# A change to a kernel

A Trainium2 kernel in raw Bass. Each change is traced through the code before it is run; then its result is given, and at the end why.

## The inputs

From the reference program:

~~~python
D_MODEL = 1024
BATCH = 1
SEQ = 256
DEPTH = 2
HEAD_DIM = 64
MOBA_HEADS = 8
MOBA_BLOCK = 256
MOBA_TOPK = 3
SB_HEADS = 8
MLA_HEADS = 8
MLA_Q_LORA = 256
MLA_KV_LORA = 128
MLA_NOPE = 64
MLA_ROPE = 32
MLA_V = 64
MLA_QK = MLA_NOPE + MLA_ROPE
ROPE_THETA = 500000.0
PARTIAL_ROT = HEAD_DIM // 4
Q_BLOCK = 128
D_FF = 2816
N_BRANCH = 3
BRANCH_W = 512
N_SUB = 3
EPS = 1e-6
MOBA_W = MOBA_HEADS * HEAD_DIM
SB_W = SB_HEADS * HEAD_DIM
SPLIT_1 = 3 * MOBA_W
SPLIT_2 = SPLIT_1 + 3 * SB_W
SPLIT_3 = SPLIT_2 + MLA_Q_LORA
SPLIT_4 = SPLIT_3 + MLA_KV_LORA
SPLIT_5 = SPLIT_4 + MLA_ROPE
N_IN = SPLIT_5 + N_BRANCH * D_MODEL
ROPE_THETA_2 = 10000.0
NORM_EPS = 1e-6
BIG = 1e9
NSA_HEADS = 8
NSA_KV_GROUPS = 2
NSA_HEADS_PER_GROUP = NSA_HEADS // NSA_KV_GROUPS
CMP_BLOCK = 32
CMP_STRIDE = 16
CMP_HIDDEN = 256
SLC_BLOCK = 64
SLC_TOPK = 16
WINDOW = 512
NSA_WIDTH = NSA_HEADS * HEAD_DIM
NSA_KV_WIDTH = NSA_KV_GROUPS * HEAD_DIM
DIFF_HEADS = 4
DIFF_QK_WIDTH = DIFF_HEADS * 2 * HEAD_DIM
def setup_inputs(seed=0):
    out = dict(first_inputs(seed))
    for name, value in second_inputs(seed + 1).items():
        if name != "x":
            out[name + "_2"] = value
    return out
def setup_inputs(seed=0):
    import zlib
    import numpy as np
    out = dict(_drawn_inputs(seed))
    spreads = {}
    factors = {'mla_q_norm': 4.281,
     'cmp_pos_k_2': 25.289,
     'cmp_k_w2_2': 2.675,
     'cmp_pos_v_2': 5.178,
     'diff_lq1_2': 4.712,
     'diff_lk1_2': 8.0,
     'diff_lq2_2': 3.483,
     'diff_lk2_2': 8.0,
     'diff_subln_2': 4.208,
     'sgu_norm_2': 8.0,
     'b_merge_2': 8.0,
     'sgu_b_2': 3.443,
     'ffn_norm_2': 2.92}
    for name, (base, spread) in spreads.items():
        noise = np.random.default_rng([zlib.crc32(name.encode()), seed]).standard_normal(out[name].shape)
        drawn = base * np.exp(spread * noise) if base else spread * noise
        out[name] = __import__('jax').numpy.asarray(drawn.astype(out[name].dtype))
    for name, factor in factors.items():
        out[name] = (out[name] * factor).astype(out[name].dtype)
    return out
~~~

## The kernel

This version passes the check below. Parts that the changes do not touch are left out, as marked.

~~~python
import math
from collections import Counter
from contextlib import ExitStack, contextmanager
import numpy as np
import concourse.bass as bass
from concourse import mybir
F32 = mybir.dt.float32
F32R = mybir.dt.float32r
I32 = mybir.dt.int32
ALU = mybir.AluOpType
ACT = mybir.ActivationFunctionType
AX = mybir.AxisListType
P = 128
S = 256
D = 1024
KD = D // P
DEPTH = 2
# ... lines 18 to 21 left out
TW = 2048
RING = 3
# ... lines 24 to 26 left out
MLA_QK = MLA_NOPE + MLA_ROPE
C_CMP, N_CMP = 32, (S - 32) // 16 + 1
# ... lines 29 to 34 left out
N_TILES = DEPTH * (B1_TILES + B2_TILES)
ADA_PER_SUB = 24
ADA_UNITS = DEPTH * 3 * ADA_PER_SUB
# ... lines 38 to 44 stand in the diff
N_MATRICES = CONSTS["invf"][0]
BLOCK1 = {}
_at = 0
# ... lines 48 to 98 left out
    "tile_used": 75, "ug_ready": 1, "vq_ready": 1, "vr_ready": 1, "vs_ready": 1, "vsum_ready": 1, "wt_ready":
# ... lines 100 to 106 left out
            "raw_full2": 2, "sil_ready": 2, "tile_used": 6}
# ... lines 108 to 111 left out
        self.eng, self.sems, self.n, self.loops = eng, sems, Counter(), []
# ... lines 113 to 118 left out
    def counts(self, name):
        self.n[name] += 1
        return self.sems[name], UNIT.get(name, 1)
    def next(self, name, k=1):
        self.n[name] += k
        return self.sems[name], self.value(name, self.n[name])
# ... lines 125 to 129 left out
        before = Counter(self.n)
# ... lines 131 to 136 left out
        before = Counter(self.n)
# ... lines 138 to 146 left out
def build(nc, w, ada, xin, cin, posin, const_in, block1_in, par1_in, block2_in, norms2_in, final_in, out):
    ctx = ExitStack()
    with ctx:
        def sb(name, shape, dt=F32):
            return ctx.enter_context(nc.sbuf_tensor(name, [P] + list(shape), dt))
        raw = sb("raw", [RING, TW])
        whi = sb("whi", [RING, TW], F32R)
        wlo = sb("wlo", [RING, TW], F32R)
        x = sb("x", [2, D])
        hx = sb("hx", [2, KD, S], F32R)
        hhi, hlo = hx[:, 0, :, :], hx[:, 1, :, :]
# ... lines 158 to 161 left out
        ff = sb("ff", [4, S])
        adat = sb("adat", [2, D])
        cact = sb("cact", [D])
        merged = sb("merged", [KD, S])
        set_a = sb("set_a", [20, S])
        set_b = sb("set_b", [12, S])
        bufA = sb("bufA", [2, 384])
# ... lines 169 to 171 left out
        tables = sb("tables", [4, S])
        tables2 = sb("tables2", [2, S])
        const = sb("const", [N_CONST])
        blk = sb("blk", [max(N_BLOCK1, N_BLOCK2)])
# ... lines 176 to 182 left out
        modc = sb("modc", [3, 24])
        modf = sb("modf", [3, 24])
# ... lines 185 to 196 left out
        ps = ctx.enter_context(nc.psum_tensor("ps", [P, 8, 512], F32))
        def c(name, rows=P):
            a, b = CONSTS[name]
            return const[0:rows, a:b]
# ... lines 201 to 206 left out
        def p1(layer, name, i=0, n=None):
            a, b = (layer * N_PAR1 + at for at in PAR1[name])
            return par1_all[:, a + i:a + i + n] if n else par1_all[:, a:b]
# ... lines 210 to 213 left out
        h32 = merged
# ... lines 215 to 217 left out
        ALONG = ((0, 0), (0, 1), (1, 0), (1, 1))
        final_row = adat[:, 0, :]
# ... lines 220 to 226 stand in the diff
                 "pj_out", "rope_done", "rot_in0", "rot_in1", "rot_in2", "rot_in3", "rot_kr",
                 "rot_mla0", "rot_mla1", "rot_mla2", "rot_mla3",
# ... lines 229 to 237 left out
        sems = {n: ctx.enter_context(nc.semaphore(n)) for n in names}
        s_load = ctx.enter_context(nc.semaphore("s_load"))
        s_x = ctx.enter_context(nc.semaphore("s_x"))
        s_first = [ctx.enter_context(nc.semaphore(f"s_first{i}")) for i in range(16)]
        s_c = ctx.enter_context(nc.semaphore("s_c"))
        s_idle = ctx.enter_context(nc.semaphore("s_idle"))
        s_const = ctx.enter_context(nc.semaphore("s_const"))
# ... lines 245 to 300 left out
        xb32 = [t[:, :, :].rearrange("p a b -> p (a b)")[:, 0:480] for t in (bufA, bufB)]
        xhi = [smallhi[:, :], yhi[:, 1, :, :].rearrange("p a s -> p (a s)")]
        xlo = [smalllo[:, :], ylo[:, 1, :, :].rearrange("p a s -> p (a s)")]
        hidT = [bufA[:, 1, 128 + 64 * i:192 + 64 * i].rearrange("p (a b) -> p a b", a=2)[:, :, 0:30] for i in range(2)]
        early = adat[:, :, :].rearrange("p a (c s) -> p (a c) s", s=S)
        late = cact[:, :].rearrange("p (c s) -> p c s", s=S)
# ... lines 307 to 318 stand in the diff
                self.q, self.k, self.units, self.scale = q, k, units, scale
                self.turns, self.values, self.pair_units = turns, values, pair_units
# ... lines 321 to 332 left out
                       lambda u: (64 * (u % 2), 64 * (u % 2) + 64), True)
        diff = Instance(q_sb, k_sb, 8, HD ** -0.5, 4, lambda u, kb: vb[:, kb, 128 * u:128 * u + 128], 1,
# ... lines 335 to 352 stand in the diff
                    .then_inc(sems[f"raw_full{j}"], 16)
            def load_ffn(first):
                with sp.Fori(0, NJ) as turn:
                    for j in range(RING):
                        sp.wait_ge(sems["lo_ready"], first + turn * RING + j + 1)
                        load(first + turn * RING + (RING + j), j)
            def load_mixer(first, tiles, beside):
                for k in range(tiles):
                    sp.wait_ge(sems["lo_ready"], first + k + 1)
                    load(first + (k + RING), k % RING)
                    beside(k)
            def exchange(dst, src, heads, half, ready):
                for head in heads:
                    for a, b in ((head, head + half), (head + half, head)):
                        sp.dma_start(dst[a:a + half], src[b:b + half]).then_inc(sems[ready], 16)
            def taken(n):
                sp.wait_ge(*T.nth("pj_out", T.n["pj_out"] + n))
            def beside_block1(k):
# ... lines 371 to 381 left out
                elif k == 23:
                    sp.wait_ge(*T.nth("rope_done", T.n["rope_done"] + 9))
                    sp.dma_start(set_a[64:96, 8:16, :], kr_turned.unsqueeze(1).broadcast_to([32, HEADS, S]))\
                        .then_inc(sems["kr_ready"], 16)
# ... lines 386 to 408 left out
            at = DEPTH * B1_TILES + (DEPTH - 1) * B2_TILES
# ... lines 410 to 414 left out
            for i in range(4):
                t, at = i // 2, slice(i % 2 * 512, i % 2 * 512 + 512)
# ... lines 417 to 420 left out
        def _(pe):
            T = Tally(pe, sems)
            mm = nc.tensor.matmul
            free6 = [None]
            fresh_h = [False]
            def blocks(out_ap, pairs, start=True, stop=True, skip=False):
                last = None
                for i, (sh, sl, mh, ml) in enumerate(pairs):
                    first, end = i == 0, i == len(pairs) - 1
# ... lines 430 to 433 left out
            def tile():
                slot = T.n["lo_ready"] % RING
                pe.wait_ge(*T.next("lo_ready"))
                return slot
# ... lines 438 to 446 left out
            def features(bank, slot, width=256, chunks=2):
                if fresh_h[0]:
                    for k in range(KD):
                        pe.wait_ge(*T.next("h_ready"))
                        for i in range(chunks):
                            col = k * width + i * P
# ... lines 453 to 471 left out
                chunk(bank, slot, 1).then_inc(*T.counts("tile_used"))
# ... lines 473 to 483 left out
                last.then_inc(*T.counts("tile_used"))
# ... lines 485 to 487 left out
            def turn_rows():
                for t in range(2):
                    for c_ in range(2):
                        pe.wait_ge(*T.next("u1_ready" if (t, c_) == (1, 0) else "u_ready"))
                        for m in range(4 * c_, 4 * c_ + 4):
                            at = (m % 2) * S + t * P
# ... lines 494 to 545 left out
            def weigh(ins, u, ready, before=lambda u: None):
# ... lines 547 to 551 left out
                first = ins.pair_units == 2 or u % 4 == 0
                for i in range(2):
                    emit = before(units[i])
                    if emit:
                        emit(o[i])
                        first = False
# ... lines 558 to 628 left out
                last.then_inc(*T.counts("tile_used"))
# ... lines 630 to 633 left out
            def output_projection(gate=None):
# ... lines 635 to 643 left out
                    rows(slot, 0, c_, 1).then_inc(*T.counts("tile_used"))
# ... lines 645 to 649 left out
                for c_ in range(2):
                    slot = tile()
                    rows(slot, 1, c_, 0).then_inc(*T.counts("bank_done"))
                    rows(slot, 1, c_, 1).then_inc(*T.counts("tile_used"))
# ... lines 654 to 656 left out
            def features_wide(bank, slot):
                order = [(i, k) for k in range(KD) for i in range(2)] if fresh_h[0] else \
                    [(i, k) for i in range(2) for k in range(KD)]
                for i, k in order:
                    if fresh_h[0] and i == 0:
                        pe.wait_ge(*T.next("h_ready"))
                    col = k * 256 + i * P
# ... lines 664 to 669 left out
            def gate_up():
                n = T.n["g_chunks"]
                T.n["g_chunks"] += 1
                for bank, summed in ((4, "ga_ready"), (6, "ua_ready")):
                    slot = tile()
                    if n >= 1:
                        pe.wait_ge(*T.nth(summed, n))
                    features_wide(bank, slot).then_inc(*T.counts("tile_used"))
            def down(parity, first=False, end=False, gate=None):
# ... lines 679 to 682 left out
                for c_, t in ((0, 0), (1, 0), (0, 1), (1, 1)):
                        last = blocks(ps[:, 2 * t + c_, :],
                                      [(yhi[:, parity, cc, t * P:(t + 1) * P], ylo[:, parity, cc, t * P:(t + 1) * P],
                                        whi[:, slot, cc * D + c_ * 512:cc * D + (c_ + 1) * 512],
                                        wlo[:, slot, cc * D + c_ * 512:cc * D + (c_ + 1) * 512]) for cc in range(2)],
                                      start=first, stop=end, skip=True)
# ... lines 689 to 696 stand in the diff
                    for parity in (1, 0):
                        gate_up()
                        down(parity)
                gate_up()
                down(1)
                down(0, end=True, gate=gate)
                keep_busy(28, 7)
                turn_rows()
# ... lines 705 to 715 stand in the diff
                    for i in range(4):
                        project("features")
# ... lines 718 to 729 left out
                    features(open_fill(), slot, width=128, chunks=1).then_inc(*T.counts("tile_used"))
# ... lines 731 to 734 left out
                    def beside_sticks(s):
                        if s == 0:
                            slot = tile()
                            bank = open_fill()
                            blocks(ps[0:96, bank, 0:S], [(whi[:, slot, k * 96:(k + 1) * 96],
                                                          wlo[:, slot, k * 96:(k + 1) * 96],
                                                          hhi[:, k, :], hlo[:, k, :]) for k in range(KD)])\
                                .then_inc(*T.counts("tile_used"))
# ... lines 743 to 752 left out
                        elif s == 2:
                            slot = tile()
                            wait_h(3)
                            for i in range(4):
                                bank = open_fill()
                                for j in range(2):
                                    col = (2 * i + j) * MLA_QK
# ... lines 760 to 764 left out
                                last.then_inc(*T.counts("tile_used" if i == 3 else "part_ready"))
                        elif s == 4:
                            slot = tile()
                            for i in range(4):
                                bank = open_fill()
                                for j in range(2):
                                    col = (2 * i + j) * P
# ... lines 772 to 782 left out
                                last.then_inc(*T.counts("tile_used" if t == 1 else "part_ready"))
# ... lines 784 to 815 left out
            for layer in range(DEPTH):
                with T.layer(LAYER2):
# ... lines 818 to 825 left out
                        tokens(open_fill(), slot).then_inc(*T.counts("tile_used"))
                    slot = tile()
                    features(open_fill(), slot, width=128, chunks=1).then_inc(*T.counts("tile_used"))
# ... lines 829 to 846 left out
                            last.then_inc(*T.counts("tile_used"))
# ... lines 848 to 872 left out
                    for h in range(HEADS):
                        a = HD * (h % 2)
                        for t in range(2):
                            col = (h - h % 2 + t) * N_CMP
# ... lines 877 to 964 left out
        def _(act):
# ... lines 966 to 972 left out
                    act.wait_ge(*T.nth("tile_used", k - (RING - 1)))
                A(whi[:, slot, :], raw[:, slot, :], ACT.Copy).then_inc(*T.counts("hi_ready"))
            def split_ahead():
                if T.n["hi_ready"] < T.n["tile_used"] + RING:
                    split_high()
            def tile_done(wait=True):
                split_ahead()
                if wait:
                    act.wait_ge(*T.next("tile_used"))
                else:
                    T.n["tile_used"] += 1
# ... lines 984 to 995 left out
            def use_ln_exp():
                act.preload_act_table_set("natural_log_exp_and_others")
# ... lines 998 to 1011 left out
            def row_root(sums, t, col, dst, ready, after=None):
                act.drain()
                if after:
                    act.wait_ge(*T.next(after))
                A(part[:, col:col + 1], sums[:, t, 1:2], ACT.Ln, bias=part[:, col:col + 1], scale=1.0 / D)
                act.drain()
                A(dst[:, t:t + 1], part[:, col:col + 1], ACT.Exp, scale=-0.5).then_inc(*ready)
            def x_square(t, c_):
                act.wait_ge(*T.next("x_ready"))
# ... lines 1021 to 1027 left out
            def unit_rows(order):
                for t, c_ in order:
                    x_square(t, c_)
                    if (t, c_) == (0, 1):
                        row_root(x_sums, 0, 2, r_x, T.counts("x_rms"))
                row_root(x_sums, 1, 3, r_x, T.counts("x_rms"), "xsq_ready")
                act.drain()
                A(unit_x[:, 1, side(0)], x[:, 1, side(0)], ACT.Copy, scale=r_x[:, 1:2]).then_inc(*T.counts("u1_ready"))
            def sublayer_end(plain, order, dones, midway=None):
# ... lines 1037 to 1043 left out
                for i, (t, c_) in enumerate(order):
                    act.wait_ge(*T.next(dones[i]))
                    result_square(t, c_)
                    if c_ == 1:
                        row_root(r_sums, t, t, r_res, T.counts("gb_rms" if t else "ga_rms"))
# ... lines 1049 to 1058 stand in the diff
                    for dst in (h32, hhi) if m >= HI_BY_SCALAR else (h32,):
                        if shift is None:
                            last = A(dst[:, m, :], src, ACT.Copy, scale=gain[:, m:m + 1])
# ... lines 1062 to 1067 stand in the diff
                A(dst, ps[:, 3, 0:S], ACT.Copy).then_inc(*T.counts("yhi_ready"))
            def exps(ins, u, t0):
                act.wait_ge(*T.next("sm_ready"))
# ... lines 1071 to 1076 left out
            def turned(ins, u, o0):
# ... lines 1078 to 1081 left out
                A(bufC[:, u % 2, :], ps[:, bank, 0:384], ACT.Copy).then_inc(*T.counts("pt_ready"))
# ... lines 1083 to 1097 left out
            def sticks(n, beside, earlier=0):
                r0, o0 = T.n["r_ready"], T.n["o_ready"] + earlier
                for s in range(HEADS + 3):
                    if s < HEADS:
                        split_ahead()
                    if 2 <= s <= HEADS + 1:
# ... lines 1104 to 1107 left out
                        A(bufC[:, u % 2, :], bufA[:, u % 2, :], ACT.Exp).then_inc(*T.counts("w_ready"))
# ... lines 1109 to 1128 left out
            def gate(i, columns, later):
# ... lines 1130 to 1181 left out
            def ffn(plain, more=True):
                def gate_up():
                    tile_done()
                    if T.n["sil_ready"] >= 1:
                        act.wait_ge(*T.nth("gu_free", T.n["sil_ready"]))
                    A(gate_sum, ps[:, 4:6, S:2 * S], ACT.Copy).then_inc(*T.counts("gb_ready"))
                    split_ahead()
                    act.wait_ge(*T.next("ga_ready"))
                    A(gate_sum, gate_sum, ACT.Silu).then_inc(*T.counts("sil_ready"))
                    act.wait_ge(*T.next("tile_used"))
                    A(up_sum, ps[:, 6:8, S:2 * S], ACT.Copy).then_inc(*T.counts("ub_ready"))
                gate_up()
                gate_up()
                tile_done(False)
                with T.loop((NJ - 3) // 2, FFN_BODY):
                    for _ in range(2):
                        gate_up()
                        tile_done(False)
                gate_up()
                use_ln_exp()
                last_tile_done(more)
                T.n["tile_used"] += 1
                last_tile_done(more)
                sublayer_end(plain, ALONG, ("bank_done", "bank_done", "bank_done", "tile_used"))
# ... lines 1206 to 1229 stand in the diff
                        tile_done()
                        take(set_a[:, 2 * i:2 * i + 2, :])
# ... lines 1232 to 1250 left out
                    A(cq_raw[:, 2, :], taken()[:, 0:S], ACT.Copy).then_inc(*T.counts("pj_out"))
# ... lines 1252 to 1254 left out
                    def beside_sticks(s):
                        if s == 0:
# ... lines 1257 to 1259 left out
                            A(kr, ps[64:96, 4 + T.n["pj_out"] % 2, 0:S], ACT.Copy).then_inc(*T.counts("pj_out"))
# ... lines 1261 to 1446 left out
        def _(v):
            T = Tally(v, sems)
            tt, ts, stt = nc.vector.tensor_tensor, nc.vector.tensor_scalar, nc.vector.scalar_tensor_tensor
# ... lines 1450 to 1456 left out
            def split_low():
                slot = T.n["lo_ready"] % RING
                v.wait_ge(*T.next("hi_ready"))
                tt(wlo[:, slot, :], raw[:, slot, :], whi[:, slot, :].bitcast(F32), ALU.subtract)\
                    .then_inc(*T.counts("lo_ready"))
            def tile_done(wait=True):
                if T.n["lo_ready"] < T.n["tile_used"] + RING:
                    split_low()
                if wait:
                    v.wait_ge(*T.next("tile_used"))
                else:
                    T.n["tile_used"] += 1
# ... lines 1469 to 1473 left out
            def shift_scale(layer, s):
                v.drain()
                tt(modf[:, s, 0:16], modc[:, s, 0:16], p1(layer, "ada_b", 24 * s, 16), ALU.add)
                v.drain()
                stt(out=modf[:, s, 8:16], in0=modf[:, s, 8:16], scalar=1.0, in1=p1(layer, "norm_pre", 8 * s, 8),
                    op0=ALU.add, op1=ALU.mult)
                v.drain()
            def gate_of(layer, s, weight):
                v.drain()
                tt(modf[:, s, 16:24], modc[:, s, 16:24], p1(layer, "ada_b", 24 * s + 16, 8), ALU.add)
                v.drain()
                stt(out=modf[:, s, 16:24], in0=modf[:, s, 16:24], scalar=1.0, in1=p1(layer, "norm_post", 8 * s, 8),
                    op0=ALU.add, op1=ALU.mult)
                if weight != 1.0:
                    v.drain()
                    ts(modf[:, s, 16:24], modf[:, s, 16:24], weight, None, ALU.mult)
                v.drain()
# ... lines 1491 to 1497 left out
            def add_result(t, ready):
                v.drain()
                v.wait_ge(*T.next(ready))
                for c_ in range(2):
                    last = stt(out=x[:, t, side(c_)], in0=res[:, t, side(c_)], scalar=r_res[:, t:t + 1],
                               in1=x[:, t, side(c_)], op0=ALU.mult, op1=ALU.add)
                    if (t, c_) != (1, 1):
                        last.then_inc(*T.counts("x_ready"))
            def add_plain(t, c_, done):
                v.wait_ge(*T.next(done))
                last = tt(x[:, t, side(c_)], x[:, t, side(c_)], ps[:, 2 * t + c_, :], ALU.add)
                if (t, c_) != (1, 1):
                    last.then_inc(*T.counts("x_ready"))
            def square_last():
                v.drain()
                last = x[:, 1, side(1)]
                nc.vector.tensor_tensor_reduce(res[:, 1, side(1)], last, last, 1.0, 0.0, ALU.mult, ALU.add,
                                               x_sums[:, 1, 1:2]).then_inc(*T.counts("xsq_ready"))
            def unit_rows():
                for t, c_ in ((0, 0), (0, 1), (1, 1)):
                    if (t, c_) != (0, 1):
                        v.wait_ge(*T.next("x_rms"))
                    ts(unit_x[:, t, side(c_)], x[:, t, side(c_)], r_x[:, t:t + 1], None, ALU.mult)\
                        .then_inc(*T.counts("u_ready"))
# ... lines 1522 to 1524 left out
            def sublayer_end(plain, order, dones):
# ... lines 1526 to 1528 left out
                else:
# ... lines 1530 to 1532 left out
                    for t, c_ in order:
                        gated(t, c_)
                        if c_:
# ... lines 1536 to 1543 stand in the diff
                        v.drain()
                    tt(hlo[:, m, :], h32[:, m, :], hhi[:, m, :].bitcast(F32), ALU.subtract)\
                        .then_inc(*T.counts("h_ready"))
                split_low()
            def new_gain():
                v.nop().then_inc(*T.counts("mods_ready"))
            def new_gate():
                v.nop().then_inc(*T.counts("gcol_ready"))
            def rope(plain, turned, dst, cos, sin, ready):
                v.wait_ge(*T.next(ready))
                tt(turned, turned, sin, ALU.mult)
                tt(plain, plain, cos, ALU.mult)
                v.drain()
                tt(dst, plain, turned, ALU.add).then_inc(*T.counts("rope_done"))
# ... lines 1558 to 1636 left out
            def merge_step(k, n, half, later=False, at=gs, bank=6):
# ... lines 1638 to 1645 left out
                if later:
                    v.wait_ge(*T.next("gt_ready"))
# ... lines 1648 to 1650 left out
                else:
                    stt(out=at, in0=at, scalar=1.0, in1=branch, op0=ALU.add, op1=ALU.mult)
                    v.drain()
                    tt(m, m, at, ALU.add).then_inc(*T.counts("m_free"))
# ... lines 1655 to 1672 left out
            def output_projection(plain, after=lambda: None):
# ... lines 1674 to 1676 left out
                if not plain:
                    take_gate()
                split_low()
                sublayer_end(plain, ACROSS, ("bank_done", "tile_used", "bank_done", "tile_used"))
# ... lines 1681 to 1687 stand in the diff
                    if own is not None:
                        ada_unit(modc[:, 2, own + i:own + i + 1])
                    elif ada_units == 3:
                        ada_unit(adac[:, i:i + 1])
                def ada(step, turn=None, count=ada_units):
                    def units():
# ... lines 1694 to 1696 left out
                        at = 16 + 3 * step if ada_units == 3 else 2 * (step - 2)
                        if turn is not None:
                            at = turn * (2 * ada_units) + at
                        nc.vector.tensor_copy(modulations[:, bass.ds(at, count)], adac[:, 0:count])
                        v.drain()
# ... lines 1702 to 1714 stand in the diff
                    v.wait_ge(*T.next("sil_ready"))
                    tt(a32, gate_sum, up_sum, ALU.mult).then_inc(*T.counts("gu_free"))
                    v.drain()
                    parity = chunk[0] % 2
                    chunk[0] += 1
                    nc.vector.tensor_copy(yhi[:, parity, 0:2, :], a32)
                    v.drain()
# ... lines 1722 to 1728 stand in the diff
                gate_up(own_gate if own_gate is None else own_gate + 3)
                tile_done(False)
                if own_gate is not None:
                    unit(2, own_gate + 3)
                ada(1)
# ... lines 1734 to 1742 left out
                T.n["tile_used"] += 1
# ... lines 1744 to 1753 left out
            for i, quarter in enumerate((0.25, 0.0)):
# ... lines 1755 to 1765 left out
                if i == 0:
                    ts(r, r, math.pi / 2, None, ALU.add)
                else:
                    ts(r, r, c("rsign"), None, ALU.mult)
# ... lines 1770 to 1800 stand in the diff
                    def rope_moba(i):
                        x_ = set_a[:, 2 * i:2 * i + 2, :]
# ... lines 1803 to 1872 left out
                        v.nop().then_inc(sems["block1_over"], 1)
# ... lines 1874 to 1888 left out
                    more = layer < DEPTH - 1
# ... lines 1890 to 1894 left out
                            v.nop().then_inc(sems["mods_ready"], 1)
# ... lines 1896 to 1898 left out
            for layer in range(DEPTH):
                with T.layer(LAYER2):
# ... lines 1901 to 2041 left out
                    tt(set_b[:, 0:4, :], set_b[:, 0:4, :], u_act, ALU.mult).then_inc(*T.counts("gh_pre"))
# ... lines 2043 to 2056 left out
                    v.nop().then_inc(*T.counts("mix_done"))
# ... lines 2058 to 2063 left out
            for t in range(2):
                for c_ in range(2):
                    tt(res[:, t, side(c_)], unit_x[:, t, side(c_)], final_row[:, side(c_)], ALU.mult).then_inc(s_final, 1)
        @block.gpsimd
        def _(g):
            g.memset(idle[:, :].bitcast(F32), 1.0).then_inc(s_idle, 1)
# ... lines 2070 to 2075 stand in the diff
            g.dma_start(tables[:, :, :], block1_in[:, N_BLOCK1:N_BLOCK1 + 4 * S]
                        .rearrange("p (a s) -> p a s", a=4)).then_inc(s_blk1, 16)
            g.dma_start(blk[:, 0:N_BLOCK1], block1_in[:, 0:N_BLOCK1]).then_inc(s_blk1, 16)
            with g.Fori(0, (ADA_UNITS - 16) // 2 - 1) as turn:
                for i in range(2):
                    g.wait_ge(sems["ada_used"], turn * 2 + i + 1)
                    g.dma_start(adat[:, i, :], ada[bass.ds(turn * 2 + (18 + i), 1), :, :]
                                .rearrange("a p n -> p (a n)")).then_inc(sems[f"ada_full{i}"], 16)
            g.wait_ge(sems["block1_over"], 1)
            for l in range(DEPTH):
                if l:
                    g.wait_ge(sems["mix_done"], l)
                g.dma_start(blk[:, 0:N_BLOCK2], block2_in[l]).then_inc(s_blk2, 16)
                g.wait_ge(s_blk2, 16 * (l + 1))
                wt = c2("sgu_wT").rearrange("p (g t) -> p g t", g=4)
                g.affine_select(out=wt, in_=wt, compare_op=ALU.is_ge, fill=0.0, base=0, pattern=[[0, 4], [1, P]],
                                channel_multiplier=-1).then_inc(sems["wt_ready"], 1)
            g.wait_ge(sems["mix_done"], DEPTH)
# ... lines 2094 to 2150 left out
def weight_tiles(inp):
# ... lines 2152 to 2156 left out
    def ffn(wg, wu, wd):
        def down(j):
            put(slab(wd[256 * j:256 * j + 256], 0, D))
        for j in range(NJ):
            put(slab(wg, 256 * j))
            put(slab(wu, 256 * j))
            if j >= 1:
                down(j - 1)
        down(NJ - 1)
# ... lines 2166 to 2190 left out
        last = inp["mix_w_branch"][l, 2]
# ... lines 2192 to 2198 left out
    for l in range(DEPTH):
# ... lines 2200 to 2208 left out
        def gate(b, half, i):
# ... lines 2210 to 2238 left out
def kernel(**inputs):
    from concourse import bacc
    from concourse.bass_utils import run_bass_kernel_spmd
# ... lines 2242 to 2247 stand in the diff
        "q_norm": columns(inp["mla_q_norm"][l]), "kv_norm": columns(inp["mla_kv_norm"][l])}) for l in range(DEPTH)], axis=1)
    block2 = []
    for l in range(DEPTH):
        w2k = inp["cmp_k_w2_2"][l].reshape(2, P, HD).transpose(1, 0, 2)
# ... lines 2252 to 2276 left out
~~~

## The check

Each version is built for the chip and then run in the instruction-level simulator with its race detector on. The run must end, and the outputs must be finite and agree with the reference within bounds. A version can fail by a data race, a semaphore race, a deadlock, NaN or inf, wrong values, a read of memory that it has not written, or a refusal by the build. The simulator fills memory that was never written with NaN and refuses most reads of bytes that still belong to an earlier tile.

## Change 1, to the kernel above

~~~diff
--- before.py
+++ after.py
@@ -38,7 +38,7 @@
 CONSTS = {}
 _at = 0
 for _name, _w in [("ident", 128), ("inv1024", 128), ("negmask", 256), ("cmask", 30), ("cmask01", 30),
-                  ("invf", 1), ("rsign", 1), ("eps", 1), ("lam_init", 4)]:
+                  ("invf", 1), ("rsign", 1), ("eps", 1), ("lam_init", 4), ("ccol", 8)]:
     CONSTS[_name] = (_at, _at + _w)
     _at += _w
 N_CONST = _at
@@ -220,7 +220,7 @@
         ident = c("ident")
         stat = ps[:, 6, :].rearrange("p (c s) -> p c s", c=2)
         names = ["raw_full0", "raw_full1", "raw_full2", "hi_ready", "lo_ready", "tile_used",
-                 "ada_full0", "ada_full1", "ada_used", "c_ready", "block1_over", "gt_ready", "first_used",
+                 "ada_full0", "ada_full1", "ada_used", "c_ready", "block1_over", "gt_ready", "first_used", "first_mods",
                  "x_ready", "sq_ready", "bank_done", "bsq_ready", "ga_rms", "gb_rms", "xsq_ready", "x_rms", "u_ready", "u1_ready", "tr_ready",
                  "gcol_ready", "grow_out", "mods_ready", "stat_ready", "t2_ready", "hh_ready", "h_ready",
                  "sil_ready", "gu_free", "a_ready", "gb_ready", "ga_ready", "ub_ready", "ua_ready",
@@ -307,12 +307,11 @@
         def gates_at(n, half):
             return early[:, 4 * half:4 * half + 4, :] if n == 1 else late if (n, half) == (2, 1) else gs
         cmpl = bufB[:, 0, 0:240]
-        first_ada = [raw[:, 1 + i // 2, (i % 2) * D:(i % 2 + 1) * D] for i in range(4)]
-        first_ada += [t.rearrange("p a s -> p (a s)") for t in
-                      (set_b[:, 0:4, :], set_b[:, 4:8, :], set_b[:, 8:12, :], set_a[:, 16:20, :],
-                       merged[:, 0:4, :], merged[:, 4:8, :], ff[:, :, :])]
-        first_ada += [adat[:, 0, :], adat[:, 1, :]]
-        first_ada += [first_ada[2], first_ada[3], first_ada[4]]
+        first_ada = [t.rearrange("p a s -> p (a s)") for t in
+                     (merged[:, 0:4, :], merged[:, 4:8, :], set_b[:, 0:4, :], set_b[:, 4:8, :], set_b[:, 8:12, :],
+                      ff[:, :, :], set_a[:, 16:20, :])]
+        first_ada += [adat[:, 0, :], adat[:, 1, :], tables[:, :, :].rearrange("p a s -> p (a s)"), blk[:, 0:D]]
+        first_ada += first_ada[2:7]
         class Instance:
             def __init__(self, q, k, units, scale, turns, values, pair_units, rows, double_turn, fused=False,
                          halves=True):
@@ -335,18 +334,18 @@
                         lambda u: (0, 128), False, fused=True)
         @block.sync
         def _(sp):
+            def first(i):
+                sp.dma_start(first_ada[i], ada[i]).then_inc(s_first[i], 16)
+            first(0)
+            first(2)
             sp.dma_start(cact[:, :], cin.partition_broadcast(P)).then_inc(s_c, 16)
-            for i in (0, 3):
-                sp.dma_start(first_ada[i], ada[i]).then_inc(s_first[i], 16)
             sp.dma_start(raw[:, 0, :], w[0]).then_inc(sems["raw_full0"], 16)
-            for i in (6, 9, 12):
-                sp.dma_start(first_ada[i], ada[i]).then_inc(s_first[i], 16)
-            for i in (13, 14, 15):
-                sp.wait_ge(sems["first_used"], i - 10)
-                sp.dma_start(first_ada[i], ada[i]).then_inc(s_first[i], 16)
-            for j, used in ((1, 2), (2, 15)):
-                sp.wait_ge(sems["first_used"], used)
-                sp.dma_start(raw[:, j, :], w[j]).then_inc(sems[f"raw_full{j}"], 16)
+            first(5)
+            sp.dma_start(raw[:, 1, :], w[1]).then_inc(sems["raw_full1"], 16)
+            for i in (11, 12, 13, 14, 15):
+                sp.wait_ge(sems["first_used"], i - 8)
+                first(i)
+            sp.dma_start(raw[:, 2, :], w[2]).then_inc(sems["raw_full2"], 16)
             T = Tally(sp, sems)
             def load(at, j):
                 sp.dma_start(raw[:, j, :], w[bass.ds(at, 1), :, :].rearrange("a p n -> p (a n)"))\
@@ -689,8 +688,47 @@
                         if end and not (t and c_):
                             last.then_inc(*T.counts("bank_done"))
                 last.then_inc(*T.counts("tile_used"))
-            def ffn(gate=None):
-                gate_up()
+            def first_units(b):
+                bank = 2 + b % 2
+                if b >= 2:
+                    pe.wait_ge(sems["first_mods"], b - 1)
+                for q in range(4):
+                    i = 4 * b + q
+                    pe.wait_ge(s_first[i], 16)
+                    for j in range(2):
+                        at = CONSTS["ccol"][0] + 2 * q + j
+                        last = mm(ps[:, bank, :], const[:, at:at + 1].broadcast_to([P, P]), first_ada[i][:, j * 512:(j + 1) * 512],
+                                  start=(q == 0 and j == 0), stop=(q == 3 and j == 1))
+                    last.then_inc(sems["first_used"], 1)
+            def pieces_wide(bank, slot, pieces):
+                for k in pieces:
+                    for i in range(2):
+                        col = k * 256 + i * P
+                        mm(ps[:, bank + i, :].rearrange("p (a s) -> p a s", a=2), whi[:, slot, col:col + P],
+                           hx[:, :, k, :], start=(k == 0), stop=False)
+                        last = mm(ps[:, bank + i, 0:S], wlo[:, slot, col:col + P], hhi[:, k, :],
+                                  start=False, stop=(k == KD - 1))
+                return last
+            def first_gate_up():
+                T.n["g_chunks"] += 1
+                a = tile()
+                pe.wait_ge(*T.next("h_ready", 2))
+                pieces_wide(4, a, (0, 1))
+                first_units(2)
+                pe.wait_ge(*T.next("h_ready", 2))
+                pieces_wide(4, a, (2, 3))
+                b = tile()
+                pieces_wide(6, b, (0, 1, 2, 3))
+                first_units(3)
+                pe.wait_ge(*T.next("h_ready", 2))
+                pieces_wide(4, a, (4, 5))
+                pieces_wide(6, b, (4, 5))
+                pe.wait_ge(*T.next("h_ready", 2))
+                pieces_wide(4, a, (6, 7)).then_inc(*T.counts("tile_used"))
+                pieces_wide(6, b, (6, 7)).then_inc(*T.counts("tile_used"))
+                fresh_h[0] = False
+            def ffn(gate=None, begin=gate_up):
+                begin()
                 gate_up()
                 down(0, first=True)
                 with T.loop((NJ - 3) // 2, FFN_BODY):
@@ -705,11 +743,14 @@
                 keep_busy(8, 2)
             pe.wait_ge(s_const, 16)
             pe.wait_ge(s_idle, 1)
+            pe.wait_ge(sems["c_ready"], 1)
+            first_units(0)
+            first_units(1)
             turn_rows()
             for layer in range(DEPTH):
                 with T.layer(LAYER1):
                     fresh_h[0] = True
-                    ffn(0)
+                    ffn(0, first_gate_up if layer == 0 else gate_up)
                     fresh_h[0] = True
                     free6[0] = None
                     pe.wait_ge(s_blk1, 32)
@@ -1049,10 +1090,8 @@
                     if i == 1 and midway:
                         midway()
                 unit_rows(((0, 0), (0, 1), (1, 0)))
-            def sublayer_begin(gain, shift=None, new_gain=True):
-                if new_gain:
-                    act.wait_ge(*T.next("mods_ready"))
-                for m in range(KD):
+            def pair_begin(gain, shift, b):
+                for m in (2 * b, 2 * b + 1):
                     if m % 2 == 0:
                         act.wait_ge(*T.next("tr_ready"))
                     src = ps[:, H_BANK[m // 2], m % 2 * S:(m % 2 + 1) * S]
@@ -1062,6 +1101,11 @@
                         else:
                             last = A(dst[:, m, :], src, ACT.Identity, scale=gain[:, m:m + 1], bias=shift[:, m:m + 1])
                     last.then_inc(*T.counts("t2_ready"))
+            def sublayer_begin(gain, shift=None, new_gain=True):
+                if new_gain:
+                    act.wait_ge(*T.next("mods_ready"))
+                for b in range(4):
+                    pair_begin(gain, shift, b)
             def pair_taken(dst, n_units):
                 T.n["o_ready"] += n_units
                 act.wait_ge(*T.nth("o_ready", T.n["o_ready"]))
@@ -1206,24 +1250,35 @@
             act.dma_start(pos_in, posin.partition_broadcast(P)).then_inc(s_pos, 16)
             act.dma_start(const[:, N_MATRICES:], const_in[:, N_MATRICES:]).then_inc(s_pos, 16)
             act.dma_start(const[:, 0:N_MATRICES], const_in[:, 0:N_MATRICES]).then_inc(s_const, 16)
-            for i in (1, 2, 4, 5, 7, 8, 10, 11):
+            for i in (1, 3, 4, 6, 7, 8, 9, 10):
                 act.dma_start(first_ada[i], ada[i]).then_inc(s_first[i], 16)
             act.wait_ge(s_pos, 32)
+            A(c("ccol"), c("ccol"), ACT.Silu).then_inc(*T.counts("c_ready"))
             act.wait_ge(s_c, 16)
             A(cact[:, :], cact[:, :], ACT.Silu).then_inc(*T.counts("c_ready"))
-            act.wait_ge(*T.next("ang_ready"))
-            A(tables2[:, :, :], tables2[:, :, :], ACT.Sin).then_inc(*T.counts("tab_ready"))
             use_ln_exp()
             unit_rows(((0, 0), (1, 0), (0, 1)))
             split_high()
             T.n["hi_ready"] += 1
             T.n["raw_full1"] += 1
+            def first_begin():
+                act.wait_ge(*T.next("mods_ready"))
+                for b in range(4):
+                    act.wait_ge(sems["first_mods"], b + 1)
+                    pair_begin(modf[:, 0, 8:16], modf[:, 0, 0:8], b)
+                    if b == 0:
+                        act.wait_ge(sems["ang_ready"], 1)
+                        A(tables2[:, :, :], tables2[:, :, :], ACT.Sin).then_inc(sems["tab_ready"], 1)
+                        use_ln_exp()
+                    elif b == 1:
+                        act.wait_ge(sems["raw_full1"], 16)
+                        A(whi[:, 1, :], raw[:, 1, :], ACT.Copy).then_inc(sems["hi_ready"], 1)
             for layer in range(DEPTH):
                 with T.layer(LAYER1):
-                    sublayer_begin(modf[:, 0, 8:16], modf[:, 0, 0:8])
                     if layer == 0:
-                        act.wait_ge(sems["raw_full1"], 16)
-                        A(whi[:, 1, :], raw[:, 1, :], ACT.Copy).then_inc(sems["hi_ready"], 1)
+                        first_begin()
+                    else:
+                        sublayer_begin(modf[:, 0, 8:16], modf[:, 0, 0:8])
                     ffn(False)
                     sublayer_begin(modf[:, 1, 8:16], modf[:, 1, 0:8])
                     for i in range(4):
@@ -1536,8 +1591,23 @@
                             add_result(t, "gb_rms" if t else "ga_rms")
                 square_last()
                 unit_rows()
-            def sublayer_begin():
-                for m in range(KD):
+            def first_block(b):
+                v.drain()
+                v.wait_ge(sems["first_used"], 4 * b + 4)
+                bank = 2 + b % 2
+                products = bufA[:, :, :].rearrange("p a s -> p (a s)")
+                for j in range(4):
+                    at = 2 * b + 8 * (j // 2) + j % 2
+                    nc.vector.tensor_tensor_reduce(products[:, j * P:(j + 1) * P], ps[:, bank, j * P:(j + 1) * P], ident, 1.0, 0.0,
+                                                   ALU.mult, ALU.add, modc[:, 0, at:at + 1])
+                v.drain()
+                for at in (2 * b, 8 + 2 * b):
+                    tt(modf[:, 0, at:at + 2], modc[:, 0, at:at + 2], p1(0, "ada_b", at, 2), ALU.add)
+                v.drain()
+                stt(out=modf[:, 0, at:at + 2], in0=modf[:, 0, at:at + 2], scalar=1.0, in1=p1(0, "norm_pre", 2 * b, 2),
+                    op0=ALU.add, op1=ALU.mult).then_inc(sems["first_mods"], 1)
+            def sublayer_begin(pieces=range(KD)):
+                for m in pieces:
                     v.wait_ge(*T.next("t2_ready"))
                     if m < HI_BY_SCALAR:
                         nc.vector.tensor_copy(hhi[:, m, :], h32[:, m, :])
@@ -1681,7 +1751,7 @@
             def last_tile_done(more):
                 if more:
                     split_low()
-            def ffn(ada_units=0, after=lambda: None, more=True, plain=False, own_gate=None):
+            def ffn(ada_units=0, after=lambda: None, more=True, plain=False, own_gate=None, ahead=False):
                 chunk = [0]
                 modulations = modc[:, :, :].rearrange("p a b -> p (a b)")
                 def unit(i, own):
@@ -1702,13 +1772,16 @@
                     if ada_units == 0 or (ada_units == 2 and turn is None):
                         return
                     units()
-                def gate_up(own=None):
+                def gate_up(own=None, ahead=False):
                     v.drain()
                     tile_done(False)
                     v.wait_ge(*T.next("gb_ready"))
                     tt(gate_sum, gate_sum, ps[:, 4:6, 0:S], ALU.add).then_inc(*T.counts("ga_ready"))
                     unit(0, own)
-                    tile_done(False)
+                    if ahead:
+                        T.n["tile_used"] += 1
+                    else:
+                        tile_done(False)
                     v.wait_ge(*T.next("ub_ready"))
                     tt(up_sum, up_sum, ps[:, 6:8, 0:S], ALU.add).then_inc(*T.counts("ua_ready"))
                     v.drain()
@@ -1722,7 +1795,7 @@
                     tt(ylo[:, parity, 0:2, :], a32, yhi[:, parity, 0:2, :].bitcast(F32), ALU.subtract)\
                         .then_inc(*T.counts("a_ready"))
                     unit(1, own)
-                gate_up(own_gate)
+                gate_up(own_gate, ahead)
                 if own_gate is not None:
                     unit(2, own_gate)
                 ada(0)
@@ -1770,31 +1843,33 @@
                 v.drain()
                 last = ts(r, r, -3.1415925, 3.1415925, ALU.max, ALU.min)
             last.then_inc(*T.counts("ang_ready"))
-            v.wait_ge(*T.next("c_ready"))
-            for i in range(16):
-                v.wait_ge(s_first[i], 16)
-                nc.vector.tensor_tensor_reduce(first_ada[i], first_ada[i], cact[:, :], 1.0, 0.0, ALU.mult, ALU.add,
-                                               modc[:, 0, i:i + 1]).then_inc(*T.counts("first_used"))
-                if i == 3:
-                    v.wait_ge(s_x, 16)
-                    for j in range(3):
-                        v.nop().then_inc(*T.counts("x_ready"))
-                    square_last()
-                elif i == 9:
-                    split_low()
-                elif i == 11:
-                    unit_rows()
+            v.wait_ge(s_x, 16)
+            T.n["x_ready"] += 3
+            square_last()
             v.wait_ge(s_load, 16 * N_LOADS)
+            v.wait_ge(s_const, 16)
+            first_block(0)
+            unit_rows()
+            split_low()
+            v.wait_ge(*T.next("c_ready", 2))
             cos1, sin1 = tables[:, 0, :], tables[:, 1, :]
             cosm, sinm = tables[64:96, 2, :], tables[64:96, 3, :]
             for layer in range(DEPTH):
                 with T.layer(LAYER1):
                     if layer == 0:
-                        shift_scale(0, 0)
                         new_gain()
-                    sublayer_begin()
+                        sublayer_begin((0, 1))
+                        first_block(1)
+                        sublayer_begin((2, 3))
+                        split_low()
+                        first_block(2)
+                        sublayer_begin((4, 5))
+                        first_block(3)
+                        sublayer_begin((6, 7))
+                    else:
+                        sublayer_begin()
                     ts(gate_b[:, 0:24], p1(layer, "b_gate"), 0.5, None, ALU.mult)
-                    ffn(ada_units=3, after=lambda: (gate_of(layer, 0, 0.5), new_gate(), shift_scale(layer, 1), new_gain()))
+                    ffn(ada_units=3, ahead=layer == 0, after=lambda: (gate_of(layer, 0, 0.5), new_gate(), shift_scale(layer, 1), new_gain()))
                     sublayer_begin()
                     v.wait_ge(s_const, 16)
                     v.wait_ge(s_blk1, 32)
@@ -2070,6 +2145,8 @@
             g.dma_start(x[:, :, :], xin).then_inc(s_x, 16)
             g.dma_start(par1_all[:, :], par1_in).then_inc(s_load, 16)
             g.dma_start(norms2_all[:, :], norms2_in[:, 0:16 * DEPTH]).then_inc(s_load, 16)
+            g.wait_ge(s_x, 16)
+            g.nop().then_inc(sems["x_ready"], 3)
             g.wait_ge(sems["first_used"], 16)
             for i in range(2):
                 g.dma_start(adat[:, i, :], ada[16 + i]).then_inc(sems[f"ada_full{i}"], 16)
@@ -2242,6 +2319,11 @@
     inp = {k: np.asarray(v) for k, v in inputs.items()}
     const, block1 = constants()
     ada = inp["ada_w"].reshape(DEPTH, D, 3 * ADA_PER_SUB, P).transpose(0, 2, 3, 1).reshape(ADA_UNITS, P, D)
+    first = np.stack([ada[[2 * b, 2 * b + 1, 8 + 2 * b, 9 + 2 * b]].reshape(4 * P, D).T.reshape(4, 2, P, 4 * P)
+                      .transpose(0, 2, 1, 3) for b in range(4)]).reshape(16, P, D)
+    ada = np.concatenate([first, ada[16:]])
+    a, b = CONSTS["ccol"]
+    const[:, a:b] = inp["c"].reshape(8, P).T
     par1 = np.concatenate([pack(PAR1, N_PAR1, {
         "ada_b": columns(inp["ada_b"][l]), "norm_pre": columns(inp["norm_pre"][l]),
         "norm_post": columns(inp["norm_post"][l]), "b_gate": columns(inp["mix_b_gate"][l]),
~~~

### Trace

1. The hunks, in order.
- `CONSTS` gains `ccol`, 8 columns after `N_MATRICES`.
- New semaphore `first_mods`.
- `first_ada` moves to `merged`, `set_b`, `ff`, `set_a[16:20]`, `adat`, `tables`, `blk`; units 11 to 15 reuse the buffers of units 2 to 6.
- SP loads units 0, 2, 5, then 11 to 15 behind `first_used`; `raw` slots 1 and 2 no longer wait on it.
- PE gains `first_units` (banks 2 and 3), `pieces_wide` and `first_gate_up` (banks 4 to 7), and a wait on `c_ready`.
- ACT splits out `pair_begin`, loads units 1, 3, 4, 6 to 10, applies Silu to `ccol`, and moves the Sin into `first_begin`.
- DVE gains `first_block` (`bufA`, `modc`, `modf`), the `ahead` flag and a new prologue.
- GpSimd posts `x_ready` by 3 after `s_x`.
- The host rearranges the first 16 units of `ada` and fills `ccol`.

2. Values. Block b gathers units 2b, 2b+1, 8+2b, 9+2b into 512 outputs. After `.T.reshape(4, 2, P, 4 * P).transpose(0, 2, 1, 3)`, unit 4b+q holds at column j*512+n the weight for d = 256q+128j+p. `ccol` column m holds c[128m+p], and the matmul takes column `2 * q + j`, which is the same d. The eight matmuls add into one bank with `start` on the first only. The reduce against `ident` picks output j*128+p into `at = 2 * b + 8 * (j // 2) + j % 2`, giving 2b, 2b+1, 8+2b, 9+2b. After the loop `at` is 8+2b, so the `stt` pairs scale columns with `norm_pre` at 2b, as `shift_scale` did. The arithmetic agrees.

3. Loading and reuse of `first_ada`. The list has 7+4+5 = 16 entries, and SP and ACT together load each index once. Can unit 11 overwrite unit 2's buffer early? Unit i waits for `first_used >= i - 8`: unit 11 needs 3, unit 15 needs 7. Only PE increments `first_used`, once per unit on its last matmul, and the Trainium skill, "TensorE: Matmul & The Clock Gate", states that matmuls start and end in program order. A value of 3 therefore means units 0 to 2 were read, and 7 covers unit 6. The reuse is ordered.

4. Aliases. `h32 = merged` holds units 0 and 1. ACT writes it in `pair_begin` after `first_mods >= 1`, which follows DVE's wait `first_used >= 4`. GpSimd refills `adat`, `tables` and `blk` after `first_used >= 16`. `ff` holds unit 14; the first `a32` write follows `tile_used` 1, which PE posts after `first_units(3)`. Where `unit_x`, `res`, `pos_in` and the prologue's `r` live is not printed.

5. `c_ready`. ACT posts 1 after the Silu of `ccol` and 2 after the Silu of `cact`. PE waits for 1 before reading `ccol`, and DVE's `T.next("c_ready", 2)` waits for 2 before the later users of `cact`. The `ccol` Silu stands behind `act.wait_ge(s_pos, 32)`, the full count of both DMAs. The stationary operand is a float32 column broadcast with step 0 and the moving operand float32 in SBUF; whether the builder accepts the step-0 form, the Trainium skill does not say.

6. Banks 2 and 3. Blocks 2 and 3 wait for `first_mods >= b - 1`, posted after DVE's reads of the same bank in blocks 0 and 1. DVE reads bank 2 after `first_used >= 4` while PE writes bank 3. `H_BANK` is not printed, so an overlap with `turn_rows` cannot be tested here. `modf` columns of block b reach ACT through `first_mods >= b + 1`.

7. Progress. PE's `turn_rows` needs `u_ready` from DVE's `unit_rows`, which follows `first_block(0)` (needs 4, already posted) and ACT's `x_rms`. DVE's `split_low` takes `hi_ready` 1 from `split_high`. Then: `first_mods` 1 and `mods_ready` let ACT post `t2_ready` 1 and 2, DVE posts `h_ready` 2, PE runs pieces 0 and 1 and `first_units(2)` (unit 11 loaded at `first_used` 3). `first_block(1)` needs 8, met. ACT pair 1 is followed by `hi_ready` 2, DVE posts `h_ready` 4 and `lo_ready` 2, so PE's second `tile()` passes. `first_units(3)` needs `first_mods` 2, met; `first_block(3)` needs 16, met. SP reaches `raw_full2` at `first_used` 7. No cycle appears in the prologue.

8. DVE split count in the first `gate_up`. On entry `lo_ready` counts 2. The first `tile_done(False)` finds 2 < 3 and splits to 3; the `ahead` branch skips the second. The old code entered with 1 and split twice, also ending at 3 with `tile_used` 2, so the totals per layer are unchanged. ACT's `split_ahead` after `gb_ready` would produce `hi_ready` 4 behind `tile_used`; its tally is untouched by the diff.

9. `x_ready`. GpSimd now posts 3 behind `g.wait_ge(s_x, 16)`, and DVE only advances its tally, having waited on `s_x` itself before `square_last`. Could later DVE increments meet ACT's first three waits? Those come at the end of the first FFN, which depends on `x_rms` from ACT, after those waits. One source alone can satisfy them.

10. The moved Sin. The removed block held `T.next("ang_ready")` and `T.counts("tab_ready")`, both outside any layer. The new lines use raw `sems[...]` with value 1, so ACT's tally skips them; no other ACT use of those names is printed. DVE posts `ang_ready` before `first_block(0)`, so the wait is met.

The neighbours on ACT are the sharper question. `pair_begin` for b = 0 ends with its last activation carrying `t2_ready`; the Sin touches only `tables2`; `use_ln_exp()` follows as it did before. No read-after-write arises on that queue.

11. Same-engine hazards in `first_block`. A drain opens it, one separates the reduces from the adds that read `modc`, and one separates the adds from the `stt`. The four reduces write disjoint columns of `bufA` (512 of 768) and of `modc`. Each has a single PSUM input. `ident` is covered by the new `v.wait_ge(s_const, 16)` and `par1_all` by `s_load`. `new_gain` is a `nop`, here with no drain between the `stt` and it, so it is no completion signal for the `stt`, but ACT also waits on `first_mods`, attached to the `stt`.

12. Banks 4 to 7 in `first_gate_up`. Each bank has one group, started at k = 0 and stopped at k = 7. Tile a posts `tile_used` 1, releasing ACT's read of banks 4 and 5 while PE writes 6 and 7. Eight `h_ready` counts are consumed, as in `features_wide`. The first write to banks 4 to 7 follows `h_ready` 2 only. If `H_BANK` names those banks, ACT would still have to read pairs 1 to 3 from them; `first_units` occupying 2 and 3 during `turn_rows` leaves only banks 0 and 1 otherwise free, so four `H_BANK` entries must include 2, 3 or 4 to 7, unless entries repeat. In the old code the bank 6 and 7 writes came after all eight `h_ready`. In the new code they start after `h_ready` 4, while pairs 2 and 3 are unread. With banks 0, 1 for pairs 2, 3 and 6, 7 for the early pairs this closes; the line is left out.

13. Weighing. The values, counts and waits on the printed lines all close. The riskiest new access is the overwrite of `set_b` by unit 11, closed by `sp.wait_ge(sems["first_used"], i - 8)`. The bank assignment of step 12 and the step-0 stationary operand rest on unprinted lines or on the builder, and cannot carry a verdict. The forecast is a pass, with a PSUM race on `H_BANK` as the likeliest alternative.

Verdict before the run: it passes the check (chance of passing: 52 in 100).

### Result

The version deadlocked.

~~~text
DeadlockException: Deadlock detected!
simulate(): machine quiescent with 41 timeline(s) still parked — deadlock:
  core 0 I-13129: parked on SemWait { wait: SyncWait { sync_type: semaphore, id: 113, ant_name: Some("first_mods"), wait_mode: sem_ge_imm, wait_value: Some(2), wait_reg: None }, receive_overhead_ns: 4 }
  core 0 I-16153: parked on SemWait { wait: SyncWait { sync_type: semaphore, id: 103, ant_name: Some("hi_ready"), wait_mode: sem_ge_imm, wait_value: Some(2), wait_reg: None }, receive_overhead_ns: 7 }
  core 0 I-19679: parked on SemWait { wait: SyncWait { sync_type: semaphore, id: 112, ant_name: Some("first_used"), wait_mode: sem_ge_imm, wait_value: Some(16), wait_reg: None }, receive_overhead_ns: 8 }
  core 0 I-19740: parked on SemWait { wait: SyncWait { sync_type: semaphore, id: 104, ant_name: Some("lo_ready"), wait_mode: sem_ge_reg, wait_value: None, wait_reg: Some("SP_tmp_86") }, receive_overhead_ns: 0 }
  core 0 I-859: parked on SemWait { wait: SyncWait { sync_type: semaphore, id: 131, ant_name: Some("h_ready"), wait_mode: sem_ge_imm, wait_value: Some(4), wait_reg: None }, receive_overhead_ns: 29 }
[cut]
~~~

## Trying a fix

The cut message shows waits for `hi_ready` 2, `first_mods` 2, `h_ready` 4 and `first_used` 16. DVE's `sublayer_begin` still ends in `split_low()`, so the new call `sublayer_begin((0, 1))` runs it after two pieces. With `lo_ready` at 1, it wants `hi_ready` 2. ACT posts that only after pair 1, behind `first_mods` 2, which DVE's later `first_block(1)` posts: a cycle. PE waits for pieces 2 and 3. The repair must split once per full `sublayer_begin`, keeping the explicit split before PE's second `tile()`. A count slip is also mended: the old code entered `ffn` with `lo_ready` 2 and left the first `gate_up` with 4. The repaired prologue enters with 3, the first `tile_done(False)` adds none, and `ahead` would skip the fourth.

~~~diff
--- before.py
+++ after.py
@@ -1615,5 +1615,6 @@
                     tt(hlo[:, m, :], h32[:, m, :], hhi[:, m, :].bitcast(F32), ALU.subtract)\
                         .then_inc(*T.counts("h_ready"))
-                split_low()
+                if KD - 1 in pieces:
+                    split_low()
             def new_gain():
                 v.nop().then_inc(*T.counts("mods_ready"))
@@ -1870,5 +1871,5 @@
                         sublayer_begin()
                     ts(gate_b[:, 0:24], p1(layer, "b_gate"), 0.5, None, ALU.mult)
-                    ffn(ada_units=3, ahead=layer == 0, after=lambda: (gate_of(layer, 0, 0.5), new_gate(), shift_scale(layer, 1), new_gain()))
+                    ffn(ada_units=3, after=lambda: (gate_of(layer, 0, 0.5), new_gate(), shift_scale(layer, 1), new_gain()))
                     sublayer_begin()
                     v.wait_ge(s_const, 16)
~~~

DVE reaches `first_block(1)` without `hi_ready` 2. It then splits tile 2 after pair 1 and tile 3 after piece 7, when ACT can post `hi_ready` 3 without DVE. Tile 4 waits for `hi_ready` 4, posted before ACT waits for `ga_ready`, so the old total returns. The remaining risks are hidden until now: the unprinted `H_BANK` against the early writes of banks 2, 3, 6 and 7, and buffers whose aliases are left out. A pass is more likely than not. Chance of passing: 74 in 100.

The patched version passed the check.

The pass bears out the cycle: with the early `split_low()` gone from the partial calls, the run ends. It is a cure and keeps the new prologue, block by block; the patched version was not run on a chip. Dropping `ahead=layer == 0` restores the old count of 4, but no run tested that edit alone, and it gives up the skipped split. The `ahead` parameters and their branch remain as dead code.

## Why change 1 failed

The rule comes from the code: each engine runs its waits in program order, so a wait hangs when its increment lies behind a wait on the waiter's own later work. Before the change, the trailing `split_low()` stood after all eight pieces, and ACT's second `hi_ready` needed nothing that DVE posts later.

A chip would hang too (not run): the Trainium skill, "Debugging Trainium Hangs", lists unsatisfiable semaphore waits as a cause.

The trace in hindsight. Step 7 went wrong. It passed from "DVE posts `h_ready` 2" to "`first_block(1)` needs 8, met" and closed with "No cycle appears in the prologue." It assumed that `sublayer_begin((0, 1))` returns after its loop, although the tail of that function is printed.

Step 8 has the same gap. "On entry `lo_ready` counts 2" is false: one prologue split, four inside the calls and one explicit make 6. "The old code entered with 1" is also false: it entered with 2, and two splits end at 4, not 3. With 6 on entry the first `tile_done(False)` would not split at all, so the step's reasoning for "the totals per layer are unchanged" does not hold. Step 1 is false on `raw` slot 2: its load still stands behind SP's wait for `first_used` 7, as step 7 says. Step 13's claim that all counts and waits close falls with these.

The two doubts left open, `H_BANK` against banks 4 to 7 and the step-0 stationary operand, concern lines that the patched version leaves as they were. The build and the simulator accepted them there.

To carry over. When a helper that was called once is now called several times on parts of its range, read it to its last line and count every wait outside the loop once per call. For each such wait, check that its producer does not wait, directly or through other engines, on something the same engine posts later.
